# A change to a kernel

A Trainium2 kernel in raw Bass for eight cores. Each change is traced through the code before it is run; then its result is given, and at the end why.

## The inputs

From the reference program:

~~~python
D_MODEL = 2048
BATCH = 8
SEQ = 2048
DEPTH = 2
N_A_LAYERS = DEPTH // 2
N_B_LAYERS = DEPTH - N_A_LAYERS
NH_A = 8
DK_A = D_MODEL // 2 // NH_A
DV_A = D_MODEL // NH_A
QK_A = NH_A * DK_A
V_A = NH_A * DV_A
CONV_A = 4
CHUNK = 64
A_IN_COLS = 2 * QK_A + 3 * V_A + 2 * NH_A
NH_B = 16
DH_B = 128
W_B = NH_B * DH_B
QBLOCK = 128
ALPHA = (2.0 * DEPTH) ** 0.25
BETA = (8.0 * DEPTH) ** -0.25
LN_EPS = 1e-5
kernel_name = "yoco_mlstm_stickbreaking_hybrid"
def setup_inputs(seed: int = 0) -> dict:
    key = jax.random.key(seed)
    ks = jax.random.split(key, 16)
    f32 = jnp.float32
    nrm = lambda k, shape: jax.random.normal(k, shape, f32)
    x = nrm(ks[0], (BATCH, SEQ, D_MODEL))
    a_w_in = nrm(ks[1], (N_A_LAYERS, D_MODEL, A_IN_COLS)) * D_MODEL ** -0.5
    i_bias = 0.1 * nrm(ks[2], (N_A_LAYERS, NH_A))
    f_bias = jnp.linspace(3.0, 6.0, NH_A, dtype=f32)[None, :] + 0.1 * nrm(ks[3], (N_A_LAYERS, NH_A))
    a_gate_b = jnp.concatenate([i_bias, f_bias], axis=-1)
    a_conv_w = nrm(ks[4], (N_A_LAYERS, CONV_A, 2 * QK_A)) * CONV_A ** -0.5
    a_conv_b = 0.01 * nrm(ks[5], (N_A_LAYERS, 2 * QK_A))
    a_head_g = 1.0 + 0.02 * nrm(ks[6], (N_A_LAYERS, V_A))
    a_w_out = nrm(ks[7], (N_A_LAYERS, V_A, D_MODEL)) * (V_A ** -0.5) * BETA
    a_ln_g = 1.0 + 0.02 * nrm(ks[8], (N_A_LAYERS, D_MODEL))
    a_ln_b = 0.02 * nrm(ks[9], (N_A_LAYERS, D_MODEL))
    kv_w = nrm(ks[10], (D_MODEL, 2 * W_B)) * D_MODEL ** -0.5
    b_w_in = nrm(ks[11], (N_B_LAYERS, D_MODEL, 2 * W_B)) * D_MODEL ** -0.5
    b_w_out = nrm(ks[12], (N_B_LAYERS, W_B, D_MODEL)) * (W_B ** -0.5) * BETA
    b_ln_g = 1.0 + 0.02 * nrm(ks[13], (N_B_LAYERS, D_MODEL))
    b_ln_b = 0.02 * nrm(ks[14], (N_B_LAYERS, D_MODEL))
    return {"x": x, "a_w_in": a_w_in, "a_gate_b": a_gate_b, "a_conv_w": a_conv_w, "a_conv_b": a_conv_b,
            "a_head_g": a_head_g, "a_w_out": a_w_out, "a_ln_g": a_ln_g, "a_ln_b": a_ln_b,
            "kv_w": kv_w, "b_w_in": b_w_in, "b_w_out": b_w_out, "b_ln_g": b_ln_g, "b_ln_b": b_ln_b}
~~~

## The kernel

This version passes the check below. Parts that the changes do not touch are left out, as marked.

~~~python
import contextlib
import math
import numpy as np
import concourse.bass as bass
import concourse.mybir as mybir
from concourse.bass_utils import run_bass_kernel_spmd
F32 = mybir.dt.float32
BF16 = mybir.dt.bfloat16
AF = mybir.ActivationFunctionType
ALU = mybir.AluOpType
AX = mybir.AxisListType
S = 2048
D = 2048
KC = 16
NT = 16
NH_A = 8
NH_B = 16
NN = NH_A * NT
# ... lines 19 to 22 left out
K = 1024
SCALE = 128.0 ** -0.5
UNITS = [(h, gq, sb) for h in range(NH_B) for gq in range(4) for sb in range(gq, -1, -1)]
# ... lines 26 to 28 left out
def width(k, i):
    h, gq, sb = UNITS[k]
    return (i + 1) * 128 if sb == gq else 512
class Plan:
# ... lines 33 to 42 left out
        self.xld = {"A": {}, "B": {}}
        self.yst = {"A": {}, "B": {}}
        self.uses = {}
        self.gbank, self.vbank, self.slot, self.slotof = [], [], {}, {}
        self.busy, self.ring, self.slots = {}, 0, 19
        self.build()
    def e(self, *a):
        self.ev.append(a)
    def nth(self, slot):
        self.uses[slot] = self.uses.get(slot, 0) + 1
        return 16 * self.uses[slot]
# ... lines 54 to 79 left out
    def g_tile(self, m, first=False):
# ... lines 81 to 85 left out
        self.slot[m] = x = min(y for y in range(self.slots) if y not in self.busy)
        self.busy[x] = m
        self.slotof.setdefault(x, []).append(m)
        self.e("gx", m)
        yield None
    def v_tile(self, m, first=False):
        self.vbank.append(self.bank() if first else 2)
        for c in range(0, KC, 8):
            self.e("v", m, c, c + 8)
            if c + 8 < KC:
                yield None
        self.e("vx", m)
# ... lines 98 to 105 stand in the diff
                if m // NT == 6:
                    self.e("ldwoa", 2, -1)
    def free_slots(self, low):
        return max((self.slotof[x][-1] for x in self.slotof if x >= low), default=-1) if not any(x >= low for x in self.busy) else None
    def qk_stream(self):
        for h in range(2, NH_A):
# ... lines 112 to 114 left out
        self.e("ldwoa", 3, -1)
    def out_stream(self, X):
        o = self.out[X]
        for t in range(NT):
            self.ldx(X, t)
            self.e("needmid", X, t)
            if X == "A":
                self.ld_mid(t)
                self.ld_mid(t + 1)
# ... lines 124 to 130 stand in the diff
                for c in range(0, KC, 4):
                    self.e("om", X, q, c, c + 4)
                    if c + 4 < KC:
# ... lines 134 to 136 left out
                    self.e("ev", X, was)
                if not o["defer"] or nb == 3:
                    self.e("ev", X, q)
# ... lines 140 to 146 stand in the diff
            if X == "A" and self.xtp:
                self.e("xt", self.xtp.pop(0))
            self.e("norm", X, t)
            o["fin"] = [(t, 0), (t, 1)]
            if t == NT - 1:
                for f in o["fin"]:
                    self.finish(X, *f)
            yield None
    def finish(self, X, t, hf):
        i, q = t % 3, self.out[X]["q"]
        self.yst[X][t, hf] = (q, f"{X}y{i}{hf}{q}", self.nth(f"{X}y{i}{hf}{q}"))
        self.e("fin", X, t, hf)
        if X == "A" and hf == 1:
            self.xtp.append(t)
    def ldx(self, X, t):
        o = self.out[X]
        if t >= NT or t <= o["loaded"] or t > o["maxx"]:
# ... lines 164 to 171 stand in the diff
            self.midl = t
            self.e("ldmid", t)
    def try_load(self):
        g = self.gst["loaded"] + 1
        if g < 4 and g <= self.gst["done"] and g - 2 <= self.gst["used"]:
            self.gst["loaded"] = g
            self.e("midg", g)
# ... lines 179 to 207 left out
    def ldwr(self, u):
        if u < 64:
            self.e("ldwr", u)
# ... lines 211 to 214 left out
            got = next(self.bstream, None)
            if got is not None:
                self.bdone = got
# ... lines 218 to 224 stand in the diff
        self.left = {"A": 15, "B": 0}
        heads = [(h, w) for h in range(2) for w in range(2)]
        e("ldhg", 0)
        e("ldhg", 1)
        for tb in range(4):
# ... lines 230 to 233 left out
            else:
# ... lines 235 to 237 left out
                for x, (h, w) in enumerate(heads):
# ... lines 239 to 243 left out
                        e("silu", was)
                    if tb == 3 and x < 3:
                        e(("gate2", "gate3", "gate4")[x])
# ... lines 247 to 253 stand in the diff
                e("ldqk", 3, 0)
                e("ldqk", 3, 1)
            tiles = range(4 * tb, 4 * tb + 4)
# ... lines 257 to 272 left out
        ktr = 0
# ... lines 274 to 279 left out
        for n in range(NN + 1):
# ... lines 281 to 289 left out
            else:
                self.opfill("A", 1)
            if n + 1 < NN:
                e("kp", n + 1)
            if n < NN:
                e("st", n)
            if n >= 1:
                e("ob", n - 1)
            if given < 672 or want:
                fill(want - want // 2)
# ... lines 300 to 306 stand in the diff
            self.flush_silu()
            if n >= 4:
                next(qks, None)
                next(qks, None)
            if n >= NN - 2 and n < NN:
# ... lines 312 to 320 stand in the diff
                    e("ldwoa", nb, self.free_slots(low))
                    self.slots = low
                    del woa[nb]
            if n == 120:
                self.ld_mid(0)
# ... lines 326 to 331 stand in the diff
        self.out["A"]["banks"] = [1, 2, 3, 7, 6, 4, 5]
        self.out["A"]["maxx"] = NT
        self.ldwr(0)
        self.ldwr(1)
        self.pull("A", 100000)
        self.ldwr(2)
        self.ldwr(3)
        self.bpull(24)
        e("xt", self.xtp.pop(0))
# ... lines 341 to 348 left out
        for k in range(NUN + 2):
# ... lines 350 to 380 left out
            def av(kk, pr):
                if 0 <= kk < NUN:
                    e("av", kk, pr)
                    h, gq, sb = UNITS[kk]
# ... lines 385 to 427 left out
acc DVE convolution steps of q/k blocks, four each
silu ACT has a q/k block in QT or KT
gif PE has the gate logits of a token block
cv DVE steps of the gate chain
ca ACT steps of the gate chain
cp PE steps of the gate chain
g PE has an o/z tile in its bank
ge ACT has the tanh and silu of an o/z tile
gt DVE has an o/z tile's product
# ... lines 437 to 443 stand in the diff
num PE has a chunk's numerators
st PE has a chunk's state update
c32 DVE has the new state
cb ACT has the new state in bf16
oa DVE steps of a chunk's head norm, six each
rs POOL has a chunk's root
mk ACT has a chunk's mixed tile
pj PE has a cross projection block in its bank
pk ACT has moved a K, Q or V block
# ... lines 453 to 456 left out
sn DVE has a lane's products
sb DVE has a lane's weights
tpp PE has half a unit's weights transposed
atc ACT has moved half a unit's transposed weights
av PE has half a unit's value sums
mx DVE has a query group's mixed values
ci DVE has the cross layer's constants
"""
for _x in "AB":
# ... lines 466 to 473 stand in the diff
SEMS += "Axb ACT has half an output tile of the self layer in bf16"
class Engine:
    def __init__(self, eng, sem):
        self.eng, self.sem, self.seen = eng, sem, {}
    def wait_ge(self, name, v):
        if v > self.seen.get(name, 0):
            self.seen[name] = v
            self.eng.wait_ge(self.sem(name), v)
def build():
# ... lines 483 to 490 left out
    a_v = dt_in("a_v", [NH_A, 128, KC, 256])
    a_gi = dt_in("a_gi", [128, KC, 16])
    a_par = dt_in("a_par", [128, 80])
    a_gate_b = dt_in("a_gate_b", [1, 16])
    a_wo = dt_in("a_wo", [4, 128, KC, 512])
    a_ln_g = dt_in("a_ln_g", [1, D])
    a_ln_b = dt_in("a_ln_b", [1, D])
    b_wp = dt_in("b_wp", [64, 128, KC, 128])
    b_wo = dt_in("b_wo", [4, 128, KC, 512])
# ... lines 500 to 506 stand in the diff
        M = es.enter_context(nc.sbuf_tensor("M", [128, 207 * 512], BF16))
        PS = [es.enter_context(nc.psum_tensor(f"PS{i}", [128, 512], F32)) for i in range(8)]
        PT = PS[7][:, :].bitcast(BF16)
        sems = {}
        def sem(name):
            if name not in sems:
                sems[name] = es.enter_context(nc.semaphore("s_" + name))
            return sems[name]
# ... lines 515 to 517 left out
        def mv(lo, cols, dt=BF16):
            nb = cols * (2 if dt == BF16 else 4)
# ... lines 520 to 531 left out
        al = Bump(205 * K + 640, 207 * K)
# ... lines 533 to 535 left out
        MV = [al(2, F32) for i in range(2)]
        LS = [al(4, F32) for i in range(2)]
# ... lines 538 to 543 left out
        KT = mv(168 * K, 8 * 512).rearrange("p (b j) -> p b j", b=8)
        al = Bump(176 * K, 205 * K + 640)
        UB = [al(515, F32) for i in range(2)]
        ACC = [al(512, F32) for i in range(2)]
        VX = [al(VW) for i in range(4)] + [mv(160 * K - 1600 * (i + 1), VW) for i in range(15)]
        GT = [al(256, F32) for i in range(4)] + [mv(160 * K - 1600 * (i + 1) + 544, 256, F32) for i in range(15)]
# ... lines 550 to 556 stand in the diff
        STM = [al(128) for i in range(2)]
        KP = [al(128) for i in range(2)]
        WW = al(128, F32)
# ... lines 560 to 567 left out
        al = Bump(128 * K, 160 * K - 15 * 1600)
# ... lines 569 to 584 left out
        MIDL = [w16((80 + 4 * i) * K, 128) for i in range(2)]
# ... lines 586 to 592 left out
        al = Bump(176 * K, 205 * K + 640)
        U = [al(514, F32) for i in range(NU)]
        P = [al(514, F32) for i in range(NP)]
        A = [al(512) for i in range(6)] + [mv((106 + i) * K, 512) for i in range(4)]
        atl = [(al.p + 31) // 32 * 32, 160 * K, 164 * K]
        AT = [mv(lo, 2048).rearrange("p (j q) -> p j q", j=4) for lo in atl]
        al.p = atl[0] + 4 * K
# ... lines 600 to 627 left out
        def tensor():
# ... lines 629 to 687 left out
            def gate2():
# ... lines 689 to 692 left out
            def gate3():
# ... lines 694 to 696 left out
            def gate4():
                pe.wait_ge("cv", 5)
                P_.matmul(PS[7][0:1, 384:512], lhsT=SMX[:, 0:1], rhs=ID32, start=True, stop=True).then_inc(sem("cp"), 1)
            def gate5():
# ... lines 701 to 731 left out
                    mm.then_inc(sem("vp"), 1)
            def sc(n):
                h, t, b, sl, col = blk(n)
# ... lines 735 to 737 left out
                P_.matmul(PS[0][:, 0:128], lhsT=KT[:, b, sl], rhs=QT[:, b, sl], start=True, stop=True).then_inc(sem("sc"), 1)
            def st(n):
                h, t, b, sl, col = blk(n)
                nb = 4 + n % 2
# ... lines 742 to 753 left out
                    P_.matmul(PS[6][:, 0:257], lhsT=KP[n % 2], rhs=VX[plan.slot[n]], start=True, stop=True).then_inc(sem("st"), 1)
            def om(X, q, lo, hi):
                t, nb = q // 4, q % 4
# ... lines 757 to 795 left out
            def fz(k, i):
                h, gq, sb = UNITS[k]
# ... lines 798 to 805 left out
            def tp(k, pr):
                h, gq, sb = UNITS[k]
# ... lines 808 to 816 left out
            def av(k, pr):
                h, gq, sb = UNITS[k]
# ... lines 819 to 834 left out
            own = dict(qk=qk, gif=gif, gate2=gate2, gate3=gate3, gate4=gate4, gate5=gate5, g=g, v=v, sc=sc,
                       st=st, om=om, pj=pj, fz=fz, tp=tp, av=av)
# ... lines 837 to 839 left out
        def scalar():
            ac, A_ = Engine(nc.scalar, sem), nc.scalar
            def qkx(j):
# ... lines 843 to 856 left out
            def silu(j):
# ... lines 858 to 860 left out
                if h >= 2:
                    ac.wait_ge("num", NT * (h - 2) + 4 * tb + 4)
                A_.activation(out=(QT, KT)[w][:, b, :], in_=ACC[j % 2], func=AF.Silu).then_inc(sem("silu"), 1)
            def gate1():
                ac.wait_ge("cv", 1)
                A_.activation(out=TMP, in_=SPF, func=AF.Exp, scale=-1.0).then_inc(sem("ca"), 1)
                ac.wait_ge("ca", 1)
                A_.activation(out=SPF, in_=TMP, func=AF.Ln, bias=1.0, scale=1.0).then_inc(sem("ca"), 1)
            def gate5():
                ac.wait_ge("cv", 12)
                A_.activation(out=WW, in_=TMP, func=AF.Exp, bias=-0.5 * math.log(128.0), scale=1.0).then_inc(sem("ca"), 1)
                ac.wait_ge("cv", 13)
                A_.activation(out=FL, in_=BP, func=AF.Exp).then_inc(sem("ca"), 1)
                A_.activation(out=DB, in_=PS[7][:, 128:256], func=AF.Exp).then_inc(sem("ca"), 1)
            def gx(m):
# ... lines 876 to 878 left out
                ac.wait_ge("oa", 6 * before(m) + 6)
                A_.activation(out=GT[x], in_=PS[plan.gbank[m]][:, 0:256], func=AF.Tanh, scale=0.5)
                A_.activation(out=GZ[p], in_=PS[plan.gbank[m]][:, 256:512], func=AF.Silu).then_inc(sem("ge"), 1)
            def vx(m):
                x, y = plan.slot[m], before(m)
                ac.wait_ge("vp", m + 1)
                if y >= 0 and y % NT < NT - 1:
                    ac.wait_ge("st", sts(y))
                elif y >= 0:
                    ac.wait_ge("num", y + 1)
                A_.copy(out=VX[x][:, 0:256], in_=PS[plan.vbank[m]][:, 0:256]).then_inc(sem("ve"), 1)
# ... lines 890 to 900 stand in the diff
                    ac.wait_ge("c32", sts(n))
                    ac.wait_ge("num", n + 1)
                    ac.wait_ge("ca", 5)
                    A_.activation(out=CB, in_=C32, func=AF.Copy, scale=DB[:, col + 8:col + 9]).then_inc(sem("cb"), 1)
# ... lines 905 to 915 stand in the diff
                                  scale=LS[p][:, 1:2]).then_inc(sem(X + "xn"), 1)
            def fin(X, t, hf):
                if X == "A":
                    ac.wait_ge("Afin", 2 * (2 * t + hf) + 2)
                    ac.wait_ge(f"d_x1t{t % 2}", 16 * (t // 2))
                    if t == 0:
                        ac.wait_ge("vp", NN)
                    A_.copy(out=XB[t % 2][:, hf * 1024:(hf + 1) * 1024], in_=SCR[X][t % 3][hf]).then_inc(sem("Axb"), 1)
            def px(j):
# ... lines 925 to 928 left out
                if kind == "Z":
                    z = 4 * h + tb
                    ac.wait_ge("mx", z - NSZ + 1)
                    if z < NSZ:
                        ac.wait_ge("Aom", 64)
                    A_.activation(out=SZ[z % NSZ], in_=PS[bank][:, :], func=AF.Sigmoid).then_inc(sem("sg"), 1)
                elif kind == "V":
                    ac.wait_ge(f"d_vt{tb}", 16 * h)
                    ac.wait_ge("Aom", 64)
                    A_.copy(out=VT[:, bsl], in_=PS[bank][:, :]).then_inc(sem("pk"), 1)
                else:
                    ac.wait_ge("Aom", 64)
                    ac.wait_ge("zf", 40 * (h - 1))
                    A_.copy(out=(KTs if kind == "K" else QTs)[h % 2][:, bsl], in_=PS[bank][:, :]).then_inc(sem("pk"), 1)
            def fz(k, i):
# ... lines 944 to 946 left out
                A_.activation(out=U[n % NU][:, 512 - w:512], in_=PS[n % 3][:, 0:w], func=AF.Sigmoid,
                              scale=-SCALE).then_inc(sem("us"), 1)
            tbuf = [PT, PS[6][:, :].bitcast(BF16)]
            def tp(k, pr):
                h, gq, sb = UNITS[k]
# ... lines 952 to 960 left out
            own = dict(qkx=qkx, silu=silu, gate1=gate1, gate5=gate5, gx=gx, vx=vx, kp=kp, st=st, ob=ob, norm=norm,
                       fin=fin, px=px, fz=fz, tp=tp, crossinit=crossinit)
# ... lines 963 to 965 left out
        def vector():
# ... lines 967 to 971 left out
            one.then_inc(sem("iv"), 1)
            V.memset(NH, -0.5)
            V.memset(SCN, 0.0).then_inc(sem("iv"), 1)
# ... lines 975 to 983 stand in the diff
                wk = lambda k: PRT[:, k * 16 + ch:k * 16 + ch + 1]
                ve.wait_ge("d_par", 32)
                ve.wait_ge("u", ucum[j + 1])
                if j >= 2:
                    ve.wait_ge("silu", silord[j - 2] + 1)
                V.tensor_scalar(out=ACC[u], in0=UB[u][:, 3:515], scalar1=wk(3), scalar2=PRT[:, 64 + ch:65 + ch],
                                op0=ALU.mult, op1=ALU.add).then_inc(sem("acc"), 1)
                for x, k in enumerate((2, 1, 0)):
                    ve.wait_ge("acc", 4 * j + 1 + x)
                    V.scalar_tensor_tensor(out=ACC[u], in0=UB[u][:, k:k + 512], scalar=wk(k), in1=ACC[u],
                                           op0=ALU.mult, op1=ALU.add).then_inc(sem("acc"), 1)
            def gate1():
# ... lines 996 to 998 left out
                V.tensor_tensor(out=SPF.rearrange("p (t h) -> p t h", h=8), in0=g3[:, :, 8:16],
                                in1=GB[:, 8:16].unsqueeze(1).broadcast_to([128, NT, 8]), op=ALU.add).then_inc(sem("cv"), 1)
                V.tensor_tensor(out=GI.rearrange("p (t h) -> p t h", h=8), in0=g3[:, :, 0:8],
                                in1=GB[:, 0:8].unsqueeze(1).broadcast_to([128, NT, 8]), op=ALU.add).then_inc(sem("cv"), 1)
            def gate2():
# ... lines 1004 to 1007 left out
            def gate3():
                ve.wait_ge("cp", 3)
                V.tensor_reduce(out=SMX[:, 0:1], in_=PS[7][:, 256:384], axis=AX.X, op=ALU.max).then_inc(sem("cv"), 1)
            def gate4():
# ... lines 1012 to 1014 left out
                V.tensor_scalar(out=hv(SD0)[:, :, 2:17], in0=th(PS[7][0:1, 128:256])[:, :, 0:15],
                                scalar1=-1.0, scalar2=None, op0=ALU.mult).then_inc(sem("cv"), 1)
# ... lines 1017 to 1024 left out
            def gate5():
# ... lines 1026 to 1031 left out
            def gx(m):
# ... lines 1033 to 1036 left out
            def sc(n):
                h, t, b, sl, col = blk(n)
# ... lines 1039 to 1043 left out
            def st(n):
                h, t, b, sl, col = blk(n)
# ... lines 1046 to 1051 left out
                else:
                    ve.wait_ge("ca", 5)
                    ve.wait_ge("c32", sts(n) - 1)
                    V.scalar_tensor_tensor(out=C32, in0=C32, scalar=DB[:, col:col + 1], in1=PS[6][:, 0:257],
                                           op0=ALU.mult, op1=ALU.add).then_inc(sem("c32"), 1)
            def oa(n):
                h, t, b, sl, col = blk(n)
                p, nb = n % 2, 4 + n % 2
                ss = lambda i: SS[p][:, i:i + 1]
                ve.wait_ge("num", n + 1)
                V.bn_stats(out=BST[p], in_=PS[nb][:, 0:256]).then_inc(sem("oa"), 1)
                ve.wait_ge("cv", 14)
                V.tensor_scalar(out=ss(4), in0=PS[nb][:, 256:257], scalar1=-1.0, scalar2=FL[:, col:col + 1],
                                op0=ALU.mult, op1=ALU.max).then_inc(sem("oa"), 1)
                ve.wait_ge("oa", 6 * n + 2)
                V.tensor_scalar(out=ss(0), in0=PS[nb][:, 256:257], scalar1=ss(4), scalar2=RT_EPS,
                                op0=ALU.max, op1=ALU.mult).then_inc(sem("oa"), 1)
                V.bn_aggr(out=BMV[p], in_=BST[p]).then_inc(sem("oa"), 1)
                ve.wait_ge("oa", 6 * n + 4)
                ve.wait_ge("mk", n - 1)
                ve.wait_ge("gm", n + 1)
                V.scalar_tensor_tensor(out=HB[p], in0=PS[nb][:, 0:256], scalar=BMV[p][:, 0:1], in1=GT[plan.slot[n]],
                                       op0=ALU.subtract, op1=ALU.mult).then_inc(sem("oa"), 1)
                V.scalar_tensor_tensor(out=ss(1), in0=ss(0), scalar=ss(0), in1=BMV[p][:, 1:2],
                                       op0=ALU.mult, op1=ALU.add).then_inc(sem("oa"), 1)
            def ev(X, q):
                t, nb = q // 4, q % 4
                seg = SCR[X][t % 3][nb // 2][:, (nb % 2) * 512:(nb % 2 + 1) * 512]
                ve.wait_ge(X + "om", q + 1)
                _, slot, v = plan.xld[X][t, nb // 2]
                ve.wait_ge("d_" + slot, v)
                V.scalar_tensor_tensor(out=seg, in0=seg, scalar=ALPHA, in1=PS[plan.ombank[X][q]][:, :],
                                       op0=ALU.mult, op1=ALU.add).then_inc(sem(X + "ev"), 1)
                ve.wait_ge(X + "ev", 2 * q + 1)
                V.bn_stats(out=STATS[t % 2][:, nb * 6:(nb + 1) * 6], in_=seg).then_inc(sem(X + "ev"), 1)
            def norm(X, t):
                p = t % 2
# ... lines 1089 to 1100 stand in the diff
                hs = slice(hf * 1024, (hf + 1) * 1024)
                ve.wait_ge(X + "xn", f + 1)
                ve.wait_ge(f"d_{X}ln", 32)
                V.tensor_tensor(out=seg, in0=seg, in1=LNG[X][:, hs], op=ALU.mult).then_inc(sem(X + "fin"), 1)
                ve.wait_ge(X + "fin", 2 * f + 1)
                V.tensor_tensor(out=seg, in0=seg, in1=LNB[X][:, hs], op=ALU.add).then_inc(sem(X + "fin"), 1)
            def px(j):
                h, kind, tb = plan.pj[j]
                if kind == "Z":
                    z = 4 * h + tb
                    ve.wait_ge("sg", z + 1)
                    V.tensor_tensor(out=SZ[z % NSZ], in0=SZ[z % NSZ], in1=PS[plan.pjbank[j]][:, :],
                                    op=ALU.mult).then_inc(sem("sz"), 1)
            def crossinit():
                for q in range(NT):
                    _, slot, v = plan.yst["A"][q, 1]
                    ve.wait_ge("d_" + slot, v)
# ... lines 1118 to 1126 left out
            def sn(k, i):
                h, gq, sb = UNITS[k]
# ... lines 1129 to 1137 left out
                ve.wait_ge("sb", n - NP + 1)
# ... lines 1139 to 1141 left out
                V.tensor_tensor_scan(out=rev(P[ps], 512 - w, 513), data0=rev(U[us], 512 - w, 513), data1=d1,
                                     initial=init, op0=ALU.mult, op1=ALU.max).then_inc(sem("sn"), 1)
            def sb(k, i):
# ... lines 1145 to 1152 left out
                V.tensor_tensor(out=A[as_][:, 0:w], in0=P[ps][:, 513 - w:513], in1=P[ps][:, 512 - w:512],
                                op=ALU.subtract).then_inc(sem("sb"), 1)
            def mix(k):
                h, gq, sb = UNITS[k]
# ... lines 1157 to 1161 left out
                    ve.wait_ge("pj", len(plan.pj))
                    dst = MIDG[gq][:, h, :]
                else:
# ... lines 1165 to 1171 stand in the diff
                    own[name](*a)
        def load_x(q, X, t):
            for hf in range(2):
                _, slot, v = plan.xld[X][t, hf]
                if t >= 3:
                    _, yslot, yv = plan.yst[X][t - 3, hf]
                    q.wait_ge("d_" + yslot, yv)
                    if X == "A":
                        q.wait_ge("Axb", 2 * (t - 3) + hf + 1)
                if X == "B":
# ... lines 1182 to 1184 left out
                    _, yslot, yv = plan.yst["A"][t, hf]
                    q.wait_ge("d_" + yslot, yv)
                elif t == 0:
                    q.wait_ge("silu", 64)
# ... lines 1189 to 1194 stand in the diff
        def store_y(q, X, t, hf):
            _, slot, v = plan.yst[X][t, hf]
            q.wait_ge(X + "fin", 2 * (2 * t + hf) + 2)
            if X == "B":
                _, xslot, xv = plan.xld["B"][t, hf]
                q.wait_ge("d_" + xslot, xv)
            q.eng.dma_start(out=y_out[t * 128:(t + 1) * 128, hf * 1024:(hf + 1) * 1024], in_=SCR[X][t % 3][hf]).then_inc(sem("d_" + slot), 16)
        def gpsimd():
            po, G = Engine(nc.gpsimd, sem), nc.gpsimd
            G.memset(ONE32, 1.0).then_inc(sem("cst"), 1)
# ... lines 1205 to 1209 left out
            def ldqk(h, w):
                s = (2 * h + w) % 4
                po.wait_ge("qk", plan.qkord[h - 2, w, 3] + 1)
                G.dma_start(out=WQK[s], in_=a_qk[8 * w + h]).then_inc(sem(f"d_wqk{s}"), 16)
            def ldxt(tb, x, c, n):
                G.dma_start(out=XTv[:, tb, c:c + n, :], in_=xT_in[tb][:, c:c + n, :]).then_inc(sem(f"d_xt{x % 2}"), 16)
            def ldg(h):
                if h >= 2:
                    po.wait_ge("g", NT * (h - 1))
                G.dma_start(out=WAG[h % 2], in_=a_g[h]).then_inc(sem(f"d_wag{h % 2}"), 16)
                if h >= 2:
                    po.wait_ge("vp", NT * (h - 1))
                G.dma_start(out=WAV[h % 2], in_=a_v[h]).then_inc(sem(f"d_wav{h % 2}"), 16)
            WQ0 = mv(112 * K, 4 * KC * 128).rearrange("p (s n) -> p s n", s=4)
            for c in range(4):
# ... lines 1225 to 1229 left out
                G.dma_start(out=WQ0[:, :, 512 * c:512 * (c + 1)], in_=a_qk0[c]).then_inc(sem(f"d_wq0{c % 2}"), 16)
            G.dma_start(out=WGI, in_=a_gi).then_inc(sem("d_wgi"), 16)
            for c in range(4):
# ... lines 1233 to 1236 left out
                G.dma_start(out=WAG[0][:, 4 * c:4 * c + 4, :], in_=a_g[0][:, 4 * c:4 * c + 4, :]).then_inc(sem(f"d_g0{c % 2}"), 16)
            for c in range(2):
                po.wait_ge(f"d_g0{c}", 32)
                G.dma_start(out=WAV[0][:, 8 * c:8 * c + 8, :], in_=a_v[0][:, 8 * c:8 * c + 8, :]).then_inc(sem(f"d_v0{c}"), 16)
            for tb in range(1, 4):
                for x in range(2):
                    if tb == 1:
                        po.wait_ge(f"d_v0{x}", 16)
                    else:
                        po.wait_ge(f"d_xt{x}", 16 + 16 * tb)
# ... lines 1247 to 1252 stand in the diff
                po.wait_ge("hg", h + 1)
                G.tensor_tensor(out=GT[x], in0=GT[x], in1=HGR[h % 2], op=ALU.mult).then_inc(sem("gm"), 1)
            def oa(n):
                p = n % 2
                po.wait_ge("iv", 3)
                po.wait_ge("oa", 6 * n + 6)
                G.tensor_tensor(out=SS[p][:, 2:3], in0=SS[p][:, 1:2], in1=NH, op=ALU.pow).then_inc(sem("rs"), 1)
            def ldwoa(nb, n):
# ... lines 1261 to 1264 left out
                if nb < 2:
                    po.wait_ge("oa", 6 * n + 6)
                    po.wait_ge("num", n + 1)
                    po.wait_ge("st", sts(n))
                elif nb == 3:
                    po.wait_ge("qk", 64)
                elif nb == 2:
                    po.wait_ge("g", 112)
# ... lines 1273 to 1280 stand in the diff
                    po.wait_ge("num", NN)
                    if u >= 2:
                        po.wait_ge("Aom", 64)
                else:
                    po.wait_ge("pj", 1 + max(j for j, (h, kind, tb) in enumerate(plan.pj) if 4 * h + "KQVZ".index(kind) == u - 4))
                G.dma_start(out=WR[u % 4], in_=b_wp[u]).then_inc(sem(f"d_wr{u % 4}"), 16)
            def ldwob(i, after):
                nb, q = i // 4, i % 4
                if after >= 0:
                    po.wait_ge("sb", after + 1)
                po.wait_ge("Aom", 64)
# ... lines 1292 to 1299 left out
                elif 4 <= i < 8:
                    for t in range(13, 16):
                        _, yslot, yv = plan.yst["A"][t, 1]
                        po.wait_ge("d_" + yslot, yv)
# ... lines 1304 to 1316 stand in the diff
        def sync():
            sp, Q = Engine(nc.sync, sem), nc.sync
            Q.dma_start(out=PRT, in_=a_par).then_inc(sem("d_par"), 16)
            Q.dma_start(out=GB, in_=a_gate_b.partition_broadcast(128)).then_inc(sem("d_par"), 16)
            def ldhg(h):
                if h >= 2:
                    sp.wait_ge("gm", NT * (h - 1))
                Q.dma_start(out=HGR[h % 2], in_=a_hg[:, h * 256:(h + 1) * 256].partition_broadcast(128)).then_inc(sem(f"d_hg{h % 2}"), 16)
# ... lines 1325 to 1343 stand in the diff
            def ldln(X):
                if X == "A":
                    sp.wait_ge("g", NN)
                else:
                    sp.wait_ge("pj", len(plan.pj))
                Q.dma_start(out=LNG[X], in_=(a_ln_g if X == "A" else b_ln_g).partition_broadcast(128)).then_inc(sem(f"d_{X}ln"), 16)
                Q.dma_start(out=LNB[X], in_=(a_ln_b if X == "A" else b_ln_b).partition_broadcast(128)).then_inc(sem(f"d_{X}ln"), 16)
            def fin(X, t, hf):
                if plan.yst[X][t, hf][0] == "sp":
                    store_y(sp, X, t, hf)
            def xt(t):
                sp.wait_ge("Axb", 2 * t + 2)
                sp.wait_ge("g", NN)
                sp.wait_ge("vp", NN)
                sp.wait_ge("qk", 64)
                Q.dma_start_transpose(out=XTv[:, t // 4, :, (t % 4) * 128:(t % 4 + 1) * 128], in_=XB[t % 2]).then_inc(sem(f"d_x1t{t % 2}"), 16)
            def px(j):
                h, kind, tb = plan.pj[j]
                if kind == "V":
                    sp.wait_ge("pk", kqvs[j])
                    if h >= 2:
                        sp.wait_ge("av", 20 * (h - 1))
                    Q.dma_start_transpose(out=VVs[h % 2][:, 4 * tb:4 * tb + 4, :], in_=VT[:, tb * 512:(tb + 1) * 512]).then_inc(sem(f"d_vt{tb}"), 16)
            def sb(k, i):
# ... lines 1368 to 1370 left out
                sp.wait_ge("sb", n + 1)
                sp.wait_ge("av", 2 * (k - NAT) + 2)
                Q.dma_start_transpose(out=AT[k % NAT][:, 0:w // 128, i * 128:(i + 1) * 128], in_=A[n % NA][:, 0:w]).then_inc(sem(f"d_tr{n % NA}"), 16)
            def mix(k):
# ... lines 1375 to 1378 left out
                sp.wait_ge("mx", z + 1)
                Q.dma_start(out=mid_b[gq][:, h, :], in_=MS[z % 3]).then_inc(sem(f"d_ms{z % 3}"), 16)
            def stored(g, hs):
                for h in hs:
                    z = 4 * h + g
                    sp.wait_ge(f"d_ms{z % 3}", 16 * (ms_before(z) + 1))
            def preload(g):
                sp.wait_ge("pj", len(plan.pj))
                stored(g, range(NH_B - 1))
                Q.dma_start(out=MIDG[g][:, 0:15, :], in_=mid_b[g][:, 0:15, :]).then_inc(sem(f"d_midg{g}"), 16)
            def midg(g):
# ... lines 1390 to 1396 stand in the diff
            for X in "AB":
                for t in range(NT):
                    for hf in range(2):
                        _, slot, v = plan.yst[X][t, hf]
                        sp.wait_ge("d_" + slot, v)
# ... lines 1402 to 1415 left out
def kernel(**inputs):
# ... lines 1417 to 1447 left out
    for i in range(8):
        xt = np.ascontiguousarray(x[i].reshape(4, 512, KC, 128).transpose(0, 3, 2, 1))
        maps.append(dict(w, x=np.ascontiguousarray(x[i]), xT=xt))
    res = run_bass_kernel_spmd(nc, maps, core_ids=list(range(8)))
    return np.stack([r["y"] for r in res.results], axis=0)
~~~

## The check

Each version is built for the chip and then run in the instruction-level simulator with its race detector on. The run must end, and the outputs must be finite and agree with the reference within bounds. A version can fail by a data race, a semaphore race, a deadlock, NaN or inf, wrong values, a read of memory that it has not written, or a refusal by the build. The simulator fills memory that was never written with NaN and refuses most reads of bytes that still belong to an earlier tile. The race detector takes semaphore waits and drains, with what follows from them, as order. Queue order serves between TensorE's matmuls and transposes, except in the row-tile case below; on another engine it does not order a compute instruction's write after an earlier compute instruction's read, whatever the distance. It also counts as data races, when nothing orders them, two engines on one PSUM bank and 32-partition quadrant, reads included; two matmuls from different row tiles of one tiling mode into one bank and quadrant; and two Pool instructions in which different Q7 cores both read or both write the same 16 partitions, the cores being counted from each operand's start partition. A wait on an engine's compute instruction covers its earlier compute instructions. Most reads of SBUF or PSUM bytes last written under another tensor's name are refused, padding included.

## Change 1, to the kernel above

~~~diff
--- before.py
+++ after.py
@@ -98,8 +98,12 @@
         yield None
     def gv_stream(self):
         for m in range(NT, NN):
+            if m % NT == 0:
+                self.e("hgs", m // NT)
             yield from self.g_tile(m)
             yield from self.v_tile(m)
+            if m % NT == 0 and m // NT + 1 < NH_A:
+                self.e("ldhg", m // NT + 1)
             if m % NT == NT - 1:
                 if m // NT + 2 < NH_A:
                     self.e("ldg", m // NT + 2)
@@ -124,7 +128,8 @@
             elif t % 4 == 0:
                 self.gst["used"] = t // 4 - 1
                 self.try_load()
-            self.ldx(X, t + 1)
+            if X == "B" or t == 0:
+                self.ldx(X, t + 1)
             for nb in range(4):
                 q = 4 * t + nb
                 self.ombank[X].append(o["banks"][q % len(o["banks"])])
@@ -140,7 +145,9 @@
                     o["ev"] = None
                 if nb in (1, 2) and o["fin"]:
                     self.finish(X, *o["fin"].pop(0))
-                if nb == 2:
+                if X == "A" and nb == 0:
+                    self.ldx(X, t + 1)
+                if nb == 2 and (X == "B" or t == 0):
                     self.ldx(X, t + 2)
                 if nb < 3:
                     yield None
@@ -164,8 +171,9 @@
             return
         o["loaded"] = t
         for hf in range(2):
-            slot = f"{X}x{t % 3}{hf}{o['q']}"
-            self.xld[X][t, hf] = (o["q"], slot, self.nth(slot))
+            xq = o["xq"] if X == "A" else o["q"]
+            slot = f"{X}x{t % 3}{hf}{xq}"
+            self.xld[X][t, hf] = (xq, slot, self.nth(slot))
         self.e("ldx", X, t)
     def ld_mid(self, t):
         if t < NT and t > self.midl:
@@ -218,7 +226,7 @@
     def build(self):
         e = self.e
         self.out = {X: dict(banks=[1, 2, 3, 7] if X == "A" else [4, 5], ev=None, fin=[], defer=False, loaded=-1,
-                            maxx=0 if X == "A" else NT, q="sp") for X in "AB"}
+                            maxx=0 if X == "A" else NT, q="sp", xq="pool") for X in "AB"}
         self.xtp, self.midl = [], -1
         self.gst = {"done": -1, "loaded": 1, "used": -1}
         self.live = {X: self.out_stream(X) for X in "AB"}
@@ -247,7 +255,6 @@
                 self.flush_silu()
             if tb == 0:
                 e("hgs", 0)
-                e("hgs", 1)
             if tb == 3:
                 e("ldqk", 2, 0)
                 e("ldqk", 2, 1)
@@ -300,7 +307,9 @@
             else:
                 self.opfill("A", 4 if n < NN else 3)
             if n >= 1:
-                e("oc", n - 1)
+                e("mt", n - 1)
+            if n >= 2:
+                e("oc", n - 2)
             if n < NN:
                 e("oa", n)
                 del self.busy[self.slot[n]]
@@ -312,9 +321,6 @@
                 self.opfill("A", 1)
             if n % 4 == 3 and (n + 5) // 4 < 32:
                 e("ktr", (n + 5) // 4)
-            if n % NT == NT - 1 and n // NT + 2 < NH_A:
-                e("ldhg", n // NT + 2)
-                e("hgs", n // NT + 2)
             for nb in list(woa):
                 low, start = woa[nb]
                 if n >= start and self.free_slots(low) is not None:
@@ -326,6 +332,7 @@
                 self.ldx("A", 0)
             if n == 125:
                 e("ldln", "A")
+        e("oc", NN - 1)
         assert not woa and given == 672
         self.bdone, self.bstream = -1, self.proj_stream()
         self.pbank = [4, 5, 1, 2, 3, 6]
@@ -437,7 +444,7 @@
 vp PE has a v tile in its bank
 ve ACT has a v tile in VX
 gm POOL has an o/z tile's product times the head norm's scale
-hg DVE has halved the scale of a head's norm
+hg POOL has halved the scale of a head's norm
 sc PE has a chunk's scores
 stm DVE has a chunk's weighted scores
 kp ACT has a chunk's weighted keys
@@ -466,8 +473,8 @@
     SEMS += f"""
 {_x}om PE has an output block in its bank
 {_x}ev DVE steps of output blocks, two each
-{_x}nm DVE steps of an output tile's norm, three each
-{_x}nrs POOL has an output tile's root
+{_x}nm DVE steps of an output tile's norm, two each
+{_x}nrs POOL has an output tile's root, then its bias
 {_x}xn ACT has half an output tile centred and scaled
 {_x}fin DVE steps of half output tiles, two each
 """
@@ -500,7 +507,7 @@
     b_ln_g = dt_in("b_ln_g", [1, D])
     b_ln_b = dt_in("b_ln_b", [1, D])
     y_out = nc.dram_tensor("y", [S, D], F32, kind="ExternalOutput").ap()
-    mid_a = nc.dram_tensor("mid_a", [NT, 128, D], BF16).ap()
+    mid_a = nc.dram_tensor("mid_a", [NT, 128, KC, 128], BF16).ap()
     mid_b = nc.dram_tensor("mid_b", [4, 128, KC, 512], BF16).ap()
     plan = Plan()
     with contextlib.ExitStack() as es:
@@ -550,7 +557,8 @@
         GZ = [al(256, F32) for i in range(2)]
         HB = [al(256, F32) for i in range(2)]
         MK = [al(256) for i in range(2)]
-        KN = [al(512).rearrange("p (t d) -> p t d", t=4) for i in range(3)]
+        KN = [al(512).rearrange("p (t d) -> p t d", t=4) for i in range(2)]
+        MKT = [al(256).rearrange("p (c j) -> p c j", c=2) for i in range(2)]
         HGR = [al(256, F32) for i in range(2)]
         C32 = al(VW, F32)
         CB = al(VW)
@@ -890,11 +898,11 @@
             def kp(n):
                 h, t, b, sl, col = blk(n)
                 i = n // 4
-                ac.wait_ge(f"d_kn{i % 3}", 16 * (i // 3 + 1))
+                ac.wait_ge(f"d_kn{i % 2}", 16 * (i // 2 + 1))
                 ac.wait_ge("ca", 3)
                 if n >= 2:
                     ac.wait_ge("st", sts(n - 2))
-                A_.activation(out=KP[n % 2], in_=KN[i % 3][:, n % 4, :], func=AF.Copy, scale=WW[:, col:col + 1]).then_inc(sem("kp"), 1)
+                A_.activation(out=KP[n % 2], in_=KN[i % 2][:, n % 4, :], func=AF.Copy, scale=WW[:, col:col + 1]).then_inc(sem("kp"), 1)
             def st(n):
                 h, t, b, sl, col = blk(n)
                 if t < NT - 1:
@@ -905,11 +913,11 @@
             def ob(n):
                 p = n % 2
                 ac.wait_ge("rs", n + 1)
-                ac.wait_ge(f"d_mk{p}", 16 * (n // 2))
+                ac.wait_ge(f"d_mt{p}", 16 * (n // 2))
                 A_.activation(out=MK[p], in_=HB[p], func=AF.Copy, scale=SS[p][:, 2:3]).then_inc(sem("mk"), 1)
             def norm(X, t):
                 p = t % 2
-                ac.wait_ge(X + "nm", 3 * t + 3)
+                ac.wait_ge(X + "nrs", 2 * t + 2)
                 for hf in range(2):
                     seg = SCR[X][t % 3][hf]
                     A_.activation(out=seg, in_=seg, func=AF.Identity, bias=LS[p][:, 3:4],
@@ -975,9 +983,6 @@
             ve.wait_ge("iv", 3)
             V.memset(hv(SD0)[:, :, 0:1], -1e30).then_inc(sem("iv"), 1)
             V.memset(Z3, 0.0).then_inc(sem("iv"), 1)
-            def hgs(h):
-                ve.wait_ge(f"d_hg{h % 2}", 16 * (h // 2 + 1))
-                V.tensor_scalar(out=HGR[h % 2], in0=HGR[h % 2], scalar1=0.5, scalar2=None, op0=ALU.mult).then_inc(sem("hg"), 1)
             def qkx(j):
                 h, w, tb = plan.qk[j]
                 u, ch = j % 2, 8 * w + h
@@ -1089,12 +1094,10 @@
                 ls = lambda i: LS[p][:, i:i + 1]
                 ve.wait_ge(X + "ev", 8 * t + 8)
                 V.bn_aggr(out=MV[p], in_=STATS[p]).then_inc(sem(X + "nm"), 1)
-                ve.wait_ge(X + "nm", 3 * t + 1)
+                ve.wait_ge(X + "nm", 2 * t + 1)
                 ve.wait_ge(X + "xn", 2 * (t - 1))
+                V.tensor_scalar(out=ls(2), in0=MV[p][:, 0:1], scalar1=-1.0, scalar2=None, op0=ALU.mult)
                 V.tensor_scalar(out=ls(0), in0=MV[p][:, 1:2], scalar1=LN_EPS, scalar2=None, op0=ALU.add).then_inc(sem(X + "nm"), 1)
-                ve.wait_ge(X + "nrs", t + 1)
-                V.tensor_scalar(out=ls(3), in0=MV[p][:, 0:1], scalar1=-1.0, scalar2=ls(1),
-                                op0=ALU.mult, op1=ALU.mult).then_inc(sem(X + "nm"), 1)
             def fin(X, t, hf):
                 f = 2 * t + hf
                 seg = SCR[X][t % 3][hf]
@@ -1165,7 +1168,7 @@
                     dst = MS[z % 3]
                     ve.wait_ge(f"d_ms{z % 3}", 16 * ms_before(z))
                 V.tensor_tensor(out=dst, in0=PS[3][:, :], in1=SZ[z % NSZ], op=ALU.mult).then_inc(sem("mx"), 1)
-            own = dict(hgs=hgs, qkx=qkx, gate1=gate1, gate2=gate2, gate3=gate3, gate4=gate4, gate5=gate5, gx=gx, sc=sc, st=st,
+            own = dict(qkx=qkx, gate1=gate1, gate2=gate2, gate3=gate3, gate4=gate4, gate5=gate5, gx=gx, sc=sc, st=st,
                        oa=oa, ev=ev, norm=norm, fin=fin, px=px, crossinit=crossinit, sn=sn, sb=sb, mix=mix)
             for name, *a in plan.ev:
                 if name in own:
@@ -1189,6 +1192,7 @@
                 elif t <= 2:
                     q.wait_ge("num", NN)
                     q.wait_ge("oa", 6 * NN)
+                    q.wait_ge("mk", NN)
                     q.wait_ge("gt", NN)
                     q.wait_ge("st", sts(NN - 1))
                 q.eng.dma_start(out=SCR[X][t % 3][hf], in_=(x_in if X == "A" else y_out)[t * 128:(t + 1) * 128, hf * 1024:(hf + 1) * 1024]).then_inc(sem("d_" + slot), 16)
@@ -1247,6 +1251,9 @@
                     ldxt(tb, x, 8 * x, 8)
             po.wait_ge("d_xt1", 80)
             ldg(1)
+            def hgs(h):
+                po.wait_ge(f"d_hg{h % 2}", 16 * (h // 2 + 1))
+                G.tensor_scalar(out=HGR[h % 2], in0=HGR[h % 2], scalar1=0.5, scalar2=None, op0=ALU.mult).then_inc(sem("hg"), 1)
             def gx(m):
                 h, x = m // NT, plan.slot[m]
                 po.wait_ge("gt", m + 1)
@@ -1273,8 +1280,10 @@
                 G.dma_start(out=WOA[nb], in_=a_wo[nb]).then_inc(sem(f"d_woa{nb}"), 16)
             def norm(X, t):
                 p = t % 2
-                po.wait_ge(X + "nm", 3 * t + 2)
+                po.wait_ge(X + "nm", 2 * t + 2)
                 G.tensor_tensor(out=LS[p][:, 1:2], in0=LS[p][:, 0:1], in1=NH, op=ALU.pow).then_inc(sem(X + "nrs"), 1)
+                po.wait_ge(X + "nrs", 2 * t + 1)
+                G.tensor_tensor(out=LS[p][:, 3:4], in0=LS[p][:, 2:3], in1=LS[p][:, 1:2], op=ALU.mult).then_inc(sem(X + "nrs"), 1)
             def ldwr(u):
                 if u < 4:
                     po.wait_ge("kp", NN)
@@ -1304,13 +1313,20 @@
                     for p in range(2):
                         po.wait_ge(f"d_x1t{p}", 128)
                 G.dma_start(out=WOB[i], in_=b_wo[nb][:, q * 4:(q + 1) * 4, :]).then_inc(sem(f"d_wob{0 if i < 10 else nb}"), 16)
+            def ldmid(t):
+                po.wait_ge("vp", 112)
+                if t >= 2:
+                    po.wait_ge("Aom", 4 * (t - 1))
+                n = NT * (NH_A - 1) + t
+                po.wait_ge(f"d_mk{n % 2}", 16 * (n // 2 + 1))
+                G.dma_start(out=MIDL[t % 2], in_=mid_a[t]).then_inc(sem(f"d_midl{t % 2}"), 16)
             def ldx(X, t):
                 if plan.xld[X][t, 0][0] == "pool":
                     load_x(po, X, t)
             def fin(X, t, hf):
                 if plan.yst[X][t, hf][0] == "pool":
                     store_y(po, X, t, hf)
-            own = dict(gx=gx, oa=oa, ldg=ldg, ldqk=ldqk, ldwoa=ldwoa, norm=norm, ldwr=ldwr, ldwob=ldwob, ldx=ldx, fin=fin)
+            own = dict(hgs=hgs, gx=gx, oa=oa, ldg=ldg, ldqk=ldqk, ldwoa=ldwoa, norm=norm, ldwr=ldwr, ldwob=ldwob, ldx=ldx, ldmid=ldmid, fin=fin)
             for name, *a in plan.ev:
                 if name in own:
                     own[name](*a)
@@ -1325,19 +1341,17 @@
             def ktr(i):
                 h, tb = i // 4, i % 4
                 sp.wait_ge("silu", silord[plan.qkord[h, 1, tb]] + 1)
-                sp.wait_ge("kp", 4 * (i - 3) + 4)
-                Q.dma_start_transpose(out=KN[i % 3], in_=KT[:, i % 8, :]).then_inc(sem(f"d_kn{i % 3}"), 16)
+                sp.wait_ge("kp", 4 * (i - 2) + 4)
+                Q.dma_start_transpose(out=KN[i % 2], in_=KT[:, i % 8, :]).then_inc(sem(f"d_kn{i % 2}"), 16)
+            def mt(n):
+                p = n % 2
+                sp.wait_ge("mk", n + 1)
+                sp.wait_ge(f"d_mk{p}", 16 * (n // 2))
+                Q.dma_start_transpose(out=MKT[p], in_=MK[p]).then_inc(sem(f"d_mt{p}"), 16)
             def oc(n):
                 h, t, p = n // NT, n % NT, n % 2
-                sp.wait_ge("mk", n + 1)
-                Q.dma_start(out=mid_a[t][:, h * 256:(h + 1) * 256], in_=MK[p]).then_inc(sem(f"d_mk{p}"), 16)
-            def ldmid(t):
-                sp.wait_ge("vp", 112)
-                if t >= 2:
-                    sp.wait_ge("Aom", 4 * (t - 1))
-                n = NT * (NH_A - 1) + t
-                sp.wait_ge(f"d_mk{n % 2}", 16 * (n // 2 + 1))
-                Q.dma_start_transpose(out=MIDL[t % 2], in_=mid_a[t]).then_inc(sem(f"d_midl{t % 2}"), 16)
+                sp.wait_ge(f"d_mt{p}", 16 * (n // 2 + 1))
+                Q.dma_start(out=mid_a[t][:, 2 * h:2 * h + 2, :], in_=MKT[p]).then_inc(sem(f"d_mk{p}"), 16)
             def ldx(X, t):
                 if plan.xld[X][t, 0][0] == "sp":
                     load_x(sp, X, t)
@@ -1390,7 +1404,7 @@
                 sp.wait_ge("Bom", 16 * (g - 1))
                 stored(g, range(NH_B))
                 Q.dma_start(out=MIDG[g % 2], in_=mid_b[g]).then_inc(sem(f"d_midg{g % 2}"), 16)
-            own = dict(ldhg=ldhg, ktr=ktr, oc=oc, ldmid=ldmid, ldx=ldx, ldln=ldln, fin=fin, xt=xt, px=px, sb=sb, mix=mix, preload=preload, midg=midg)
+            own = dict(ldhg=ldhg, ktr=ktr, mt=mt, oc=oc, ldx=ldx, ldln=ldln, fin=fin, xt=xt, px=px, sb=sb, mix=mix, preload=preload, midg=midg)
             for name, *a in plan.ev:
                 if name in own:
                     own[name](*a)
~~~

### Trace

1. The hunks, in diff order:
- `gv_stream` emits `hgs` at each head's first tile and `ldhg` for the next head after it.
- `out_stream` moves A's x load to the end of `nb == 0`. `ldx` uses queue `xq="pool"`, giving semaphores `d_Ax…pool`.
- `hgs 1` is dropped from tb 0. The loop emits `mt(n-1)` and `oc(n-2)`, with a tail `oc(127)`. The old `ldhg`/`hgs` block goes.
- `mid_a` becomes [16,128,16,128].
- KN goes from 3 buffers to 2, and MKT (2 x 256 bf16) is new.
- ACT `kp` counts modulo 2, `ob` waits on `d_mt`, and `norm` waits on `nrs` 2t+2.
- DVE loses `hgs`. Its `norm` makes two `nm` increments and writes ls(2).
- `load_x` gains `mk >= NN`.
- Pool gains `hgs`, the bias product and `ldmid`.
- SP gets `ktr` modulo 2, `mt` and a new `oc`, and loses `ldmid`.

2. Head scale. Pool `hgs(h)` waits `d_hg{h%2}` at 16*(h//2+1): h=0 gives 16, h=2 gives 32, h=7 gives 64 on d_hg1. `ldhg(h+1)` follows tile 16h, so heads 2 to 7 each load once. SP `ldhg(2)` waits gm 16, `ldhg(3)` gm 32 and `ldhg(7)` gm 96, so every product using the old contents has finished before the overwrite. Could the wait be circular? gm 16h comes from tiles before 16h, emitted earlier. `gx` still waits `hg >= h+1`, which covers Pool reading data that Pool wrote. The Trainium skill's GPSIMD page says consecutive Pool instructions are no barrier between Q7 cores, and this wait answers that warning. `tensor_scalar` on SBUF raises no PSUM question.

3. KN. `ktr(i)` waits `kp` 4(i-2)+4. i=2 waits 4, i=3 waits 8 and i=31 waits 120: in each case all four readers of the same buffer are done. At n=3 the plan emits ktr 2 with kp(4) already emitted, and at n=7 ktr 3. ACT's first use of i=2 is kp(8) at n=7, waiting d_kn0 at 32. The last, i=31, waits d_kn1 at 256, its sixteenth transpose. The initial ktr calls are left out.

4. Space and alignment. The third KN took 1024 B; two MKTs take 2 x 512 = 1024 B in the same place. Later buffers do not move. A KN buffer was already a transpose destination there, and 512 is a multiple of 32. The dtype is bf16, the partition count 128 and the destination SBUF, as the DMA page asks of a transpose.

5. MK, MKT and DRAM. `ob(0)` waits d_mt0 0; `ob(2)` waits 16, from mt(0), emitted at n=1 while ob(2) comes at n=3. `mt(2)` waits mk 3 and d_mk0 16, from oc(0), emitted at n=2 before mt(2) at n=3. `oc(2)` waits d_mt0 32. Middle: mt(64) waits d_mk0 512. Last: mt(127) is emitted at n=128, waits d_mk1 at 1008 (oc(125)), and the tail oc(127) waits d_mt1 at 1024. Each semaphore has one DMA outstanding, so partial increments cannot mix.

6. Layout. `MK[p]` is [token, 256]; transposed, MKT[p][feature, c, token] with c=0,1. `oc` stores it at columns 2h:2h+2, so mid_a[t][p,2h+c,j] holds feature (2h+c)*128+p of token j. The old whole-row transpose gave MIDL that order, and the plain load keeps it. Heads 0 to 7 fill chunks 0 to 15. All transposes in the printed lines stay on SP, so no second crossbar stream appears.

7. `ldmid` on Pool. t=0 waits d_mk0 at 16*57=912, chunk 112; t=15 waits d_mk1 at 1024, chunk 127. Chunks 16h+t share a parity, so earlier heads' stores are covered. MIDL reuse at t=2 waits Aom 4, and t=15 waits 56, tile 13's end. Could Pool stall on its own later work? ldmid(0) is emitted at n=120 and needs oc(112) from n=114. At tile 1 the order is ldx(1), then ldmid(2), so DVE's `ev` has its x load queued before Pool blocks. The opfill gating is left out, but only tiles 0 and 1 lie near it.

8. x loads. With `maxx` 0 only tile 0 loads in the chunk phase; tile 1's top loads x1, its nb 0 loads x2, tile 2's nb 0 loads x3. load_x(3) waits the y store of tile 0, emitted in tile 1 at nb 1 and 2, and Axb 1 or 2. For t=15 the store of tile 12 was emitted in tile 13. No cycle: Pool `norm(t-3)` precedes these.

9. Moving the load off SP drops SP's earlier `mk` waits. The added `q.wait_ge("mk", NN)` supplies them. Does SCR[A][1] or [2] overlap MKT, which oc(127) may still read? Neither d_mt nor d_mk for chunk 127 is waited before ldx(1). SCR's placement is left out. The old load did not await oc(127)'s read of MK either, but that does not speak for the old KN[2] bytes. This remains the open risk.

10. Norm. At t=0 bn_aggr makes nm 1; ls(2), without an increment, precedes ls(0), which makes nm 2. The check lets a wait cover earlier instructions of the engine, so Pool's wait nm 2 covers ls(2). Pool makes nrs 1, waits it, writes LS 3 and makes nrs 2; ACT waits nrs 2. t=15: nm 31 and 32, nrs 31 and 32. Overwriting LS at t=2 waits xn 2, so tile 0's ACT reads are finished, and through them Pool's. MV at t=2 follows DVE's wait for nm 3, which covers tile 0's readers. The bias is (-mean)*rstd as before, and all operands are SBUF [P,1] starting at partition 0.

11. Reuse in the cross layer: ACT and SP writes there follow Aom 64, which follows ldmid(14) and ldmid(15), hence both final d_mk counts and their transposes. The removed SP waits leave `xt` with its own Axb, g, vp and qk.

12. No printed line yields a fault. The riskiest new access is MKT's reuse, closed by `sp.wait_ge(f"d_mk{p}", 16 * (n // 2))`. The residual doubt is the hidden SCR placement against the last MKT reads, which would show as a data race. The forecast is a pass.

Verdict before the run: it passes the check (chance of passing: 77 in 100).

### Result

The version passed the check. It also gave the right result on a Trainium2 chip.

## Why change 1 passed

A near version failed with a data race:

~~~text
RaceCondition: Single-core race (core 0)
WRITE(M) without proper synchronization with prior op READ(M) which is Activation instruction #1004, but this WRITE is only synchronized with Activation instructions through #1003. The current op is SDMA packets on SWDGE queue 0 (qPoolDynamic) engines 0,1,2,3,4,5,6,7,8,9,10,11,12,13,14,15 (#61 on engine 0).
Prior Instruction I-14320 : ACT Activation out=[dt.bfloat16@M_set+99424:[[105984, 128], [1, 256]]] in=[dt.float32@M_set+49200:[[52992, 128], [1, 256]], 0, dt.float32@M_set+52426:[[52992, 128], [1, 1]], 0] func=ActivationFunctionType.Copy  update:S[s_mk]++1
[cut]
~~~

From that version to this one:

~~~diff
--- before.py
+++ after.py
@@ -1193,4 +1193,5 @@
                     q.wait_ge("num", NN)
                     q.wait_ge("oa", 6 * NN)
+                    q.wait_ge("mk", NN)
                     q.wait_ge("gt", NN)
                     q.wait_ge("st", sts(NN - 1))
~~~

The easiest place to break was the self-layer x load, which moves from SP to Pool (`xq="pool"`). It overwrites scratch that `ob` reads, `HB`. In the old kernel SP ran `oc(127)` first, and its `sp.wait_ge("mk", n + 1)` gave mk 128 before tiles 1 and 2 were loaded. Pool runs no `oc`. Of the waits already in `load_x`, `oa` 768 carries only mk 126, because DVE's `oa(127)` waits `mk` n-1. That covers `ob(125)`, so `ob(126)` and `ob(127)` are left free. `q.wait_ge("mk", NN)` covers both.

The near version lacks exactly that line. Its message names an Activation Copy that increments s_mk, with a float32 input at M_set+49200 and a [P,1] scale. That is `ob` reading `HB[p]` and `SS[p][:, 2:3]`. The writer is a DMA on qPoolDynamic, synchronised only through #1003. The chunk is likely 126 and the load likely tile 1 or 2, since the message prints neither.

The deciding rule is the check's: only waits and drains, and what follows from them, order a write after another engine's read. The waits come from the code. The version passed the check and gave the right result on the chip; the near version on a chip was not run.

The trace in hindsight. The forecast was right. Step 9 decided it: it saw that leaving SP drops the earlier `mk` waits and that `q.wait_ge("mk", NN)` supplies them. It did not work out that `oa` 768 reaches only mk 126, and step 12 ranked MKT's reuse as riskier. Step 9's placement of SCR and step 7's opfill gating rested on left-out lines. The pass settles for the check that the last MKT reads do not race with the x loads; the message shows that the Pool write does meet bytes `ob` reads.

To carry over. When a DMA moves to another engine's queue, list the waits the old queue had already made before it, and work out how far the new queue's waits reach for each reader of the overwritten bytes.
